# A change to a kernel

A Trainium2 kernel in raw Bass. Each change is traced through the code before it is run; then its result is given, and at the end why.

## The inputs

From the reference program:

~~~python
D_MODEL = 1024
BATCH = 1
SEQ = 256
DEPTH = 1
GRID_W = 64
CTX_LEN = 256
N_MIXERS = 4
N_MOD = 6
EPS = 1e-6
FFN_HIDDEN = -(-8 * D_MODEL // (3 * 256)) * 256
GLA_HEADS = 4
GLA_QK = D_MODEL // 2
GLA_VD = D_MODEL
GLA_DK = GLA_QK // GLA_HEADS
GLA_DV = GLA_VD // GLA_HEADS
GLA_RANK = 16
GLA_GATE_NORM = 16.0
GLA_CHUNK = 64
GLA_IN = 2 * GLA_QK + GLA_VD + D_MODEL + 2 * GLA_RANK
HY_SHORT = 3
HY_BANDS = 16
HY_EMB = 1 + 2 * HY_BANDS
HY_FILTER_DIM = 64
HY_DECAY_TARGET = 1e-2
HY_FAST_DECAY = 0.3
HY_SLOW_DECAY = 1.5
ML_HEADS = 4
ML_INNER = 2 * D_MODEL
ML_DH = ML_INNER // ML_HEADS
ML_BLOCK = 4
ML_NBLOCKS = ML_INNER // ML_BLOCK
ML_CONV = 3
ML_CHUNK = 64
S5_GROUP = 16
S5_GROUPS = D_MODEL // S5_GROUP
S5_STATE = 64
S5_DT_MIN = 1e-3
S5_DT_MAX = 1e-1
N_GLA = (DEPTH + 3) // N_MIXERS
N_HY = (DEPTH + 2) // N_MIXERS
N_ML = (DEPTH + 1) // N_MIXERS
N_S5 = DEPTH // N_MIXERS
CHUNK = 64
A_HEADS = 8
A_DK = 128
A_DV = 128
A_CONV = 4
A_W = A_HEADS * A_DV
B_HEADS = 16
def setup_inputs(seed=0):
    out = dict(first_inputs(seed))
    for name, value in second_inputs(seed + 1).items():
        if name != "x":
            out[name + "_2"] = value
    return out
def setup_inputs(seed=0):
    import zlib
    import numpy as np
    out = dict(_drawn_inputs(seed))
    spreads = {}
    factors = {'gla_norm_g': 5.529,
     'b_ada_2': 3.086,
     'b_gate_2': 8.0,
     'a_log_2': 5.908,
     'norm_a_2': 8.0,
     'rel_bias_2': 5.005,
     'ln1_b_2': 2.781,
     'b_conv_ffn_2': 7.932,
     'ln2_b_2': 2.849}
    for name, (base, spread) in spreads.items():
        noise = np.random.default_rng([zlib.crc32(name.encode()), seed]).standard_normal(out[name].shape)
        drawn = base * np.exp(spread * noise) if base else spread * noise
        out[name] = jnp.asarray(drawn.astype(out[name].dtype))
    for name, factor in factors.items():
        out[name] = (out[name] * factor).astype(out[name].dtype)
    return out
~~~

## The kernel

This version passes the check below. Parts that the changes do not touch are left out, as marked.

~~~python
from contextlib import ExitStack
import concourse.bass as bass
from concourse import mybir
import numpy as np
F32 = mybir.dt.float32
F32R = mybir.dt.float32r
I32 = mybir.dt.int32
ALU = mybir.AluOpType
ACT = mybir.ActivationFunctionType
AX_X = mybir.AxisListType.X
P = 128
D = 1024
KT = D // P
T = 256
# ... lines 15 to 20 left out
DH, DDK = 8, 128
# ... lines 22 to 63 left out
ADDED = [p for p, name in enumerate(SOLVE) if name in ("T2", "T4", "T8", "W")]
# ... lines 65 to 82 left out
def two_blocks(nc, panels, x, ctx_x, columns, c_rows, w_glr, w_gate, w_beta_a, head_rows, rel_bias, out):
    _, first, stream = plan_stream()
    place = {entry: n for n, entry in enumerate(stream)}
    with ExitStack() as ctx:
        def sb(name, shape, dt=F32, scope=ctx):
            return scope.enter_context(nc.sbuf_tensor(name, shape, dt))
        signals = {}
        def S(name):
            if name not in signals:
                signals[name] = ctx.enter_context(nc.semaphore(name))
            return signals[name]
        PB = ctx.enter_context(nc.psum_tensor("panel_banks", [P, TURNS, 512], F32))
        MB = ctx.enter_context(nc.psum_tensor("work_banks", [P, 4, 512], F32))
        raw = sb("raw", [P, RAW, HALF])
        whi = sb("w_hi", [P, PARTS, HALF], F32R)
        wlo = sb("w_lo", [P, PARTS, HALF], F32R)
        xt = sb("x_t", [P, KT, T])
        cols = sb("columns", [P, NCOL])
        ident = sb("ident", [P, P])
        ones = sb("ones", [P, T])
        twice_diag = sb("twice_diag", [P, P])
        cwide = sb("c_wide", [P, D])
        modc = sb("mod_cols", [P, 48, 2])
        mod2 = sb("mod2_cols", [P, 48])
        cact = sb("c_act", [P, 2, 8])
        sc_a = sb("scale_a", [P, 2, 8])
        gcol = sb("gate_cols", [P, 8])
        rs = sb("rs", [P, 512])
        eps = sb("eps", [P, 4])
        m16t, m16, d32, d64 = (rs[:, n * P:n * P + P] for n in range(4))
        dec = sb("g_decay", [P, 8, 4])
        ends = sb("g_ends", [P, 8])
        above = rs[:, T:T + P]
        below = rs[:, T + P:T + 2 * P]
# ... lines 117 to 123 stand in the diff
            hhi = sb("act_hi", [P, 16, T], F32R, scope)
            hlo = sb("act_lo", [P, 16, T], F32R, scope)
        sb("under_hi", [P, KT, T])
        bq = sb("band_q", [P, KT, T])
        sb("under_lo", [P, KT, T])
        bk = sb("band_k", [P, KT, T])
        def arena(name, size, scope):
            tensor, at = sb(name, [P, size], F32, scope), [0]
            def take(*shape, at_=None):
                n = int(np.prod(shape))
                start = at[0] if at_ is None else at_
                if at_ is None:
                    at[0] += n
                assert start + n <= size, (name, start + n, size)
                names = "abcd"[:len(shape)]
                view = tensor[:, start:start + n]
                if len(shape) > 1:
                    view = view.rearrange(f"p ({' '.join(names)}) -> p {' '.join(names)}",
                                          **{k: v for k, v in zip(names, shape)})
                return view
# ... lines 144 to 146 left out
        with ExitStack() as scope:
# ... lines 148 to 152 left out
            g_x = take(8, 2 * T)
            g_a = take(GH, 4, T, at_=take.at[0] - 4096)
            e_at = take.at[0]
# ... lines 156 to 158 left out
            g_soft = take(8, 2 * T)
            g_k3 = take(8, T, at_=e_at + 4096)
            g_q3 = take(8, T, at_=e_at + 6144)
            s_at = take.at[0]
# ... lines 163 to 170 stand in the diff
            mod_rows = take(8, 256, at_=GH * T)[0:4]
            row_sum = ends[0:4, 0:2]
            h1 = take(KT, 2 * T, at_=s_at)
            g_sq = take(GH, 2, T, at_=e_at + 2048)
            g_rs = take(GH, T, at_=e_at + 4096)
            assert s_at + 4096 <= WORK
        with ExitStack() as scope:
            fhi = sb("hidden_hi", [P, FT, T], F32R, scope)
            cparts = fhi[:, 0, 0:32].rearrange("p (a b) -> p a b", b=4)
            flo = sb("hidden_lo", [P, FT, T], F32R, scope)
# ... lines 181 to 189 left out
        with ExitStack() as scope:
            take = arena("mix_work", WORK, scope)
            m_at = take.at[0]
            qkv = take(24, T)
            zs = take(KT, T)
            kb = take(DH, T)
            eg = take(DH, T)
            vb = take(2, D)
            rs2 = vb.rearrange("p a b -> p (a b)")
            dm = take(DH, 384)
# ... lines 200 to 203 left out
            s_a, s_n, s_nt, s_u = ([take(8, P, at_=t_at + 1024 * n), take(8, P, at_=m_at + at)]
                                   for n, at in enumerate((10240 + 1024, 8192, 8192 + 1024, 10240)))
            a21 = take(8, P, at_=t_at + 4096)
            vn.append(take(D, at_=t_at))
# ... lines 208 to 214 stand in the diff
            bv = take(2, D, at_=m_at + 2048)
            bx = take(BH, T, at_=m_at + 8192)
            bp = take(2, 384, at_=m_at + 12288)
            bpt = take(2, 384, at_=m_at + 13056)
            bst = take(2, 8, at_=m_at + 13824)
            ga = take(16, T, at_=m_at + 14336)
            ya = take(KT, T, at_=m_at + 18432)
            yb = take(KT, T, at_=m_at + 20480)
            ob = take(KT, T, at_=m_at + 22528)
        rows_dram = nc.dram_tensor("delta_rows", (DH, 2 * T), F32)
        block = ctx.enter_context(nc.Block())
        @block.sync
        def _(sp):
# ... lines 228 to 243 left out
        def _(pool):
# ... lines 245 to 256 left out
            step(pool.memset(ones[:], 1.0))
            step(pool.memset(ident[:], 0.0))
            keep(ident[:], ALU.not_equal, 0, [[-1, P]], 1, 1.0)
# ... lines 260 to 269 left out
            step(pool.memset(twice_diag[:], 1.0))
            keep(twice_diag[:], ALU.not_equal, 0, [[-1, P]], 1, 2.0)
            step(pool.memset(eps[:, 0:1], EPS_RMS))
            step(pool.memset(eps[:, 1:2], EPS_LN))
# ... lines 274 to 282 stand in the diff
            step(pool.memset(above, 1.0))
            keep(above, ALU.is_ge, -1, [[-1, P]], 1)
            step(pool.memset(below, 1.0))
            keep(below, ALU.is_ge, -1, [[1, P]], -1)
# ... lines 287 to 291 left out
            for n, b in enumerate((0, 2)):
                pool.wait_ge(S("decay_diff"), n + 1)
                o = dm[:, :, b * P:b * P + P]
                pool.affine_select(out=o, in_=o, compare_op=ALU.is_ge, fill=NEG, base=0, pattern=[[0, DH], [1, P]],
                                   channel_multiplier=-1).then_inc(S("decay_masked"), 1)
        @block.tensor
        def _(pe):
# ... lines 299 to 303 left out
            def open_half(j, h):
                pe.wait_ge(S("parts_ready"), 2 * j + h + 1)
            def take_turn():
                t = turn[0]
                turn[0] += 1
                if t >= TURNS:
                    pe.wait_ge(S("panel_evacuated"), t - TURNS + 1)
                return t % TURNS
            def three_pass(out_, weights, moving, start, stop):
                (a_hi, a_lo), (b_hi, b_lo) = weights, moving
                for p, (a, b) in enumerate(((a_hi, b_hi), (a_hi, b_lo), (a_lo, b_hi))):
# ... lines 315 to 317 left out
            def quarter(j, h, m, b, x_unit, nf=1, ready=None):
                o = PB[:, b[m], :] if nf == 2 else PB[:, b[0], m * T:m * T + T]
                for k in range(4 * h, 4 * h + 4):
                    w0 = k % 4 * 256 + m * P
                    if ready and m == 0:
                        pe.wait_ge(S(ready), k + 1)
                    ins = three_pass(o, tuple(w[:, w0:w0 + P] for w in parts_of(j, k)),
                                     tuple(v[:, x_unit(k):x_unit(k) + nf, :] for v in (hhi, hlo)),
                                     start=(k == 0 and (nf == 2 or m == 0)), stop=(k == KT - 1))
                if m:
                    ins.then_inc(S("multiplied"), 1)
            def panel(j, x_unit, nf=1, ready=None):
                b = [take_turn() for _ in range(nf)]
                for h in range(2):
                    open_half(j, h)
                    for m in range(2):
                        quarter(j, h, m, b, x_unit, nf, ready)
# ... lines 335 to 349 left out
            def row_product(a):
                if a >= TURNS:
                    pe.wait_ge(S("rows_read"), a - TURNS + 1)
                for h in range(2):
# ... lines 354 to 361 left out
                    else:
                        v = 2 * SPLIT_ROWS.index(a) + h
                        pe.wait_ge(S("rows_lower"), v + 1)
                        for k in range(4):
                            for n, w in enumerate((whi, wlo)):
# ... lines 367 to 370 left out
            def turn_rows(q):
                for a in (2 * q, 2 * q + 1):
                    pe.wait_ge(S("rows_read"), a + 1)
                    for m in range(2):
                        o = MB[:, (q + 1) % 4, 4 * (a % 2) + 2 * m:4 * (a % 2) + 2 * m + 2]
                        rows = slice(m * P, m * P + P)
                        if a in WHOLE_ROWS:
                            ins = pe.transpose(o, mod_rows[0:2, a, rows], ident[0:2, 0:2])
                        else:
                            ins = pe.matmul(o, mod_rows[:, a, rows], row_sum, start=True, stop=True)
# ... lines 381 to 386 left out
            for k in range(4):
                ins = pe.matmul(MB[:, 0, :], ones[:, 0:P], sq1[:, k, :], start=(k == 0), stop=(k == 3))
# ... lines 389 to 401 left out
            pair = lambda k: 2 * k
            j = 0
            panel(j, pair, 2, "h1_lo")
            j += 1
# ... lines 406 to 421 stand in the diff
                j += 1
            def ctx_scores():
                pe.wait_ge(S("gate_biased"), 8)
                pe.wait_ge(S("ctx_keys"), 1)
# ... lines 426 to 431 left out
            def lat_scores():
                pe.wait_ge(S("lat_keys"), 1)
                for h in range(GH):
                    pe.wait_ge(S("ctx_weights"), h + 1)
                    for n, (key, query) in enumerate(((g_k1[:, h, 0:P], g_q1[:, h, 0:P]), (g_k2[:, 0, h, :], g_q2[:, 0, h, :]),
# ... lines 437 to 456 left out
            def gla_norm(h):
                pe.wait_ge(S("gla_squares"), h + 1)
                for v in range(2):
                    ins = pe.matmul(PB[:, h // 2, (h % 2) * T:(h % 2) * T + T], ones[:, 0:P], g_sq[:, h, v, :],
# ... lines 461 to 463 left out
            for i in range(4):
# ... lines 465 to 475 left out
                token_panel(j, pair, [(0, 0), (0, P), (1, 0), (1, P)])
# ... lines 477 to 506 left out
            for i in range(22):
                panel(j, single, ready=None if i else "h2_lo")
                j += 1
            def project_hidden(j, first_turn, name):
                turn[0] = first_turn
                banks = {}
                def part(f, m):
                    if m // 2 not in banks:
                        banks[m // 2] = take_turn()
# ... lines 516 to 519 left out
                def tile(f, ms):
                    open_half(j, f % 2)
                    pe.wait_ge(S(name), f + 1)
                    for m in ms:
                        ins = part(f, m)
                    return ins
                for i in range(11):
# ... lines 527 to 535 left out
                    else:
                        for n in range(2):
                            open_half(j, n)
                            pe.wait_ge(S(name), f + n + 1)
                        for m in range(KT):
                            for n in range(2):
                                ins = part(f + n, m)
# ... lines 543 to 550 left out
            for r in range(4):
                norm_part("squares", 8, r, sq2)
            for i in range(12):
                panel(j, single, ready=None if i else "h3_lo")
# ... lines 555 to 574 stand in the diff
                                    start=True, stop=True)
                ins.then_inc(S("qk_sums"), 1)
            filled, held = [0], []
            def fill(step):
                while filled[0] < FILL.get(step, 0):
                    q = filled[0]
                    if q % 4 == 0:
                        held[:] = [take_turn()]
                    if q % 2 == 0:
                        open_half(j + q // 4, q // 2 % 2)
                    if not 48 <= q < 64:
                        quarter(j + q // 4, q // 2 % 2, q % 2, held, single)
# ... lines 587 to 592 left out
            pe.wait_ge(S("tok_ready"), 1)
# ... lines 594 to 600 left out
            for r, (rhs, tj, ti) in enumerate(((kb, 0, 0), (kb, 1, 1), (kb, 0, 1), (qkv, 0, 0), (qkv, 1, 1), (qkv, 0, 1))):
# ... lines 602 to 605 left out
                for h in range(DH):
# ... lines 607 to 610 left out
            def solve_step(t, p):
# ... lines 612 to 625 left out
                for m in range(8):
                    if p < 15:
                        o = MB[:, 2 * t + m // 4, (m % 4) * P:(m % 4) * P + P]
                        if lhs is None:
                            ins = pe.transpose(o, (u if p == 0 else tt)[:, m, :], ident[:])
# ... lines 631 to 713 left out
            def band_out(h):
                pe.wait_ge(S("probs_turned"), h + 1)
                r = slice(BDH * (h % 2), BDH * (h % 2) + BDH)
                if h % 4 == 0:
                    out_bank[:] = [take_turn()]
                o = PB[r, out_bank[0], (h // 2 % 2) * T:(h // 2 % 2) * T + T]
                vcols = slice(h * BDH, h * BDH + BDH)
# ... lines 721 to 735 left out
            for _ in range(4):
                panel(j, upper)
                j += 1
            pe.wait_ge(S("ob_lo"), 1)
            for _ in range(4):
                panel(j, single)
                j += 1
            for i in range(4):
                panel(j, upper, ready=None if i else "merged_lo")
# ... lines 745 to 750 left out
            for i in range(22):
                panel(j, single, ready=None if i else "h4_lo")
# ... lines 753 to 760 left out
        def _(act):
            def exp_table():
                act.preload_act_table_set("natural_log_exp_and_others")
            act.dma_start(cols[:], columns).then_inc(S("columns_landed"), 16)
            act.dma_start(xt[:], x).then_inc(S("x_landed"), 16)
            act.dma_start(xc, ctx_x).then_inc(S("ctx_landed"), 16)
# ... lines 767 to 773 stand in the diff
                steps[0] += 1
                ins.then_inc(S("act_step"), 1)
                act.wait_ge(S("act_step"), steps[0])
            def upper_half(v):
                while done[0] <= min(v, 2 * N_SPLIT - 1):
# ... lines 779 to 793 left out
            def factor(out_, sums, n, which, name):
                then(act.activation(out_, sums, ACT.Ln, scale=1.0 / n, bias=eps[:, which:which + 1]))
                act.activation(out_, out_, ACT.Exp, scale=-0.5).then_inc(S(name), 1)
# ... lines 797 to 818 left out
            def h1_upper(q):
                for k in (2 * q, 2 * q + 1):
                    for s in range(2):
                        act.wait_ge(S("h1_scaled"), 2 * k + s + 1)
                        o = h1[:, k, s * T:s * T + T]
                        ins = act.activation(o, o, ACT.Identity, bias=modc[:, k, s:s + 1])
                    ins.then_inc(S("h1_ready"), 1)
                for k in (2 * q, 2 * q + 1):
                    act.wait_ge(S("h1_ready"), k + 1)
                    act.activation(hhi[:, 2 * k:2 * k + 2, :].rearrange("p a b -> p (a b)"), h1[:, k, :], ACT.Copy)\
# ... lines 829 to 858 left out
            def pair(b):
# ... lines 860 to 866 left out
            for d in range(2):
                x4, e4 = (v[:, 4 * d:4 * d + 4, :] for v in (g_x, g_soft))
                act.wait_ge(S("gate_biased"), 4 * d + 4)
                then(act.activation(e4, x4, ACT.Abs))
                then(act.activation(e4, e4, ACT.Exp, scale=-1.0))
                act.activation(e4, e4, ACT.Ln, bias=eps[:, 2:3]).then_inc(S("gate_soft"), 1)
            def decays(d):
                act.wait_ge(S("cumulated"), d + 1)
                q4, k4, dec4 = g_q1[:, 4 * d:4 * d + 4, :], g_k1[:, 4 * d:4 * d + 4, :], dec[:, 4 * d:4 * d + 4, :]
                act.activation(k4, q4, ACT.Exp, scale=-1 / 16).then_inc(S("gate_exp"), 1)
# ... lines 877 to 885 left out
            for i in range(2):
                decays(i)
                product(j)
                act.activation(g_q[:, 2 * i:2 * i + 2, :], pair(bank()), ACT.Copy).then_inc(S("panel_evacuated"), 1)
                upper_parts(j + 2)
                j += 1
            for i in range(4):
                product(j)
                act.activation(g_r[:, 2 * i:2 * i + 2, :], pair(bank()), ACT.Silu).then_inc(S("panel_evacuated"), 1)
# ... lines 895 to 905 left out
            for h in range(GH):
                act.wait_ge(S("ctx_scores"), h + 1)
                act.activation(g_a[:, h, 2:4, :], pair(MB[:, h, :]), ACT.Copy).then_inc(S("ctx_weights"), 1)
            for i in range(4):
# ... lines 910 to 918 left out
                if i == 0:
                    for h in range(GH):
                        act.wait_ge(S("lat_scores"), h + 1)
                        act.activation(g_a[:, h, 0:2, :], pair(MB[:, h, :]), ACT.Copy).then_inc(S("lat_weights"), 1)
# ... lines 923 to 944 left out
            def evacuate_scaled(b, r, scale):
                act.activation(sq2[:, 2 * r:2 * r + 2, :], pair(b), ACT.Square).then_inc(S("squares"), 1)
# ... lines 947 to 959 left out
            def flat(v):
                return v.rearrange("p a b -> p (a b)")
# ... lines 962 to 972 left out
            upper_tiles("h2_scaled", lambda k: h2[:, k, :], "h2_hi", bias=lambda k: modc[:, 24 + k, 0:1])
# ... lines 974 to 995 left out
            for r in range(4):
                hidden_out(0, r)
                b = bank()
                act.activation(sq2[:, 2 * r:2 * r + 2, :], pair(b), ACT.Square).then_inc(S("squares"), 1)
                for m in range(2):
                    f = 2 * r + m
                    ins = act.activation(y1[:, f, :], b[:, m * T:m * T + T], ACT.Identity, scale=gcol[:, f:f + 1])
                ins.then_inc(S("panel_evacuated"), 1)
            act.wait_ge(S("norm_sum"), 4)
# ... lines 1005 to 1016 stand in the diff
                b = bank()
                for m in range(2):
                    ins = act.activation(cy[:, i % 2, m, :], b[:, m * T:m * T + T], ACT.Identity,
                                         scale=col("conv_a_2", 72 + 2 * i + m))
                ins.then_inc(S("conv_begun"), 1)
                upper_parts(j + 2)
                if i == 0:
                    delta_rows()
                act.wait_ge(S("conv_done"), i + 1)
                act.activation(qkv[:, 2 * i:2 * i + 2, :], cy[:, i % 2, :, :], ACT.Silu)\
# ... lines 1027 to 1035 stand in the diff
                if i in (6, 10):
                    n = i // 10
                    act.wait_ge(S("panel_evacuated"), first["qkv"][1] + 4 * n + 4)
                    act.activation(sq3[:, 8 * n:8 * n + 8, :], qkv[:, 8 * n:8 * n + 8, :], ACT.Square)\
                        .then_inc(S("qk_squares"), 1)
                j += 1
            taken = [0]
            def tend(step):
                while 2 * taken[0] + 2 <= tended(step):
                    g = taken[0]
                    upper_half(2 * j + g + PARTS)
                    if g % 2 and g < 32:
# ... lines 1048 to 1051 left out
                        act.activation(dst, pair(bank()), ACT.Copy, scale=BDH ** -0.5 if i // 4 == 1 else 1.0)\
# ... lines 1053 to 1057 left out
            act.activation(rs2, all_banks, ACT.Ln, bias=eps[:, 0:1]).then_inc(S("sums_read"), 1)
            act.wait_ge(S("sums_read"), 1)
            act.activation(rs2, rs2, ACT.Exp, scale=-0.5).then_inc(S("qk_factor"), 1)
            tend("k_sums")
            act.wait_ge(S("qk_sums"), 2)
            act.activation(rsq, all_banks, ACT.Ln, bias=eps[:, 0:1]).then_inc(S("sums_read"), 1)
            act.wait_ge(S("decay_diff"), 3)
            act.wait_ge(S("decay_masked"), 2)
            act.activation(flat(dm), flat(dm), ACT.Exp).then_inc(S("decay_exp"), 1)
            act.wait_ge(S("sums_read"), 2)
            act.activation(rsq, rsq, ACT.Exp, scale=-0.5).then_inc(S("qk_factor"), 1)
# ... lines 1069 to 1071 left out
            for p in range(len(SOLVE)):
                for t in range(2):
                    dst = {"A": s_a, "N2": s_u, "N2T": s_n, "N4": s_nt, "N4T": s_u, "N8": s_n, "T": s_nt, "U": s_u}\
                        .get(SOLVE[p])
                    if dst:
                        act.wait_ge(S(f"solve_product{t}"), p + 1)
                        if p < 15:
                            ins = act.activation(flat(dst[t]), flat(MB[:, 2 * t:2 * t + 2, :]), ACT.Copy)
# ... lines 1080 to 1093 left out
            for c, name in enumerate(("begun", "corrected")):
                act.wait_ge(S("corrected"), c + 1)
                act.activation(vn[c], flat(MB[:, 0:2, :]), ACT.Copy).then_inc(S("v_new"), 1)
# ... lines 1097 to 1105 left out
            for b in range(4):
                act.wait_ge(S("delta_out"), b + 1)
                act.activation(odq[:, 2 * b:2 * b + 2, :], pair(MB[:, b, :]), ACT.Square).then_inc(S("delta_squares"), 1)
# ... lines 1109 to 1114 left out
            def evacuate_gates(i):
                act.wait_ge(S("multiplied"), 2 * (j + 16 + i) + 2)
                b = bank()
                for m in range(2):
                    ins = act.activation(ga[:, 2 * i + m, :], b[:, m * T:m * T + T], ACT.Identity,
                                         bias=col("b_gate_2", 2 * i + m))
# ... lines 1121 to 1127 left out
            for h in range(BH):
# ... lines 1129 to 1138 left out
                if h % 4 == 3:
                    act.wait_ge(S("band_out"), h + 1)
                    act.activation(ob[:, 2 * g:2 * g + 2, :], pair(bank()), ACT.Copy).then_inc(S("panel_evacuated"), 1)
# ... lines 1142 to 1146 left out
            act.activation(flat(hhi[:, 8:16, :]), flat(od), ACT.Copy).then_inc(S("oa_hi"), 1)
# ... lines 1148 to 1153 left out
            act.activation(flat(hhi[:, 0:8, :]), flat(ob), ACT.Copy).then_inc(S("ob_hi"), 1)
# ... lines 1155 to 1171 left out
            for i in range(4):
                product(j)
                b = bank()
                for m in range(2):
                    f = 2 * i + m
                    ins = act.activation(y3[:, f, :], b[:, m * T:m * T + T], ACT.Identity,
                                         scale=mod2[:, 16 + f:17 + f])
# ... lines 1179 to 1181 left out
            def layer_norm(count, name, dst, done_name):
                act.wait_ge(S("ln_sum"), count)
                act.activation(rs[:, 0:T], MB[:, 0, 0:T], ACT.Copy, scale=1.0 / D).then_inc(S("ln_mean"), 1)
# ... lines 1185 to 1202 left out
            for i in range(22):
                product(j)
                b = bank()
                for m in range(2):
                    ins = act.activation(f_u[:, i % 2, m, :], b[:, m * T:m * T + T], ACT.Identity,
                                         scale=col("conv_ffn_2", 88 + 22 * m + i),
                                         bias=col("b_conv_ffn_2", 22 * m + i))
# ... lines 1210 to 1222 left out
            for r in range(4):
                hidden_out(1, r)
                b = bank()
                for m in range(2):
                    f = 2 * r + m
                    ins = act.activation(y3[:, f, :], b[:, m * T:m * T + T], ACT.Identity,
                                         scale=mod2[:, 40 + f:41 + f])
# ... lines 1230 to 1232 left out
        def _(dve):
            done = [0]
            steps = [0]
            def then(ins):
                steps[0] += 1
                ins.then_inc(S("dve_step"), 1)
                dve.wait_ge(S("dve_step"), steps[0])
# ... lines 1240 to 1250 left out
            def flat(v):
                return v.rearrange("p a b -> p (a b)")
# ... lines 1253 to 1259 left out
            def accumulate_half():
# ... lines 1261 to 1267 left out
                dve.tensor_tensor_reduce(raw[:, u % RAW, :], raw[:, u % RAW, :], cwide[:], 1.0, 0.0,
                                         ALU.mult, ALU.add, dst).then_inc(S("accumulated"), 1)
# ... lines 1270 to 1273 left out
            dve.tensor_tensor(row_sum, ident[0:4, 0:2], ident[0:4, 2:4], ALU.add)
# ... lines 1275 to 1281 left out
            then(ins)
            dve.tensor_tensor(sq1[:, 0:4, 0:T], sq1[:, 0:4, 0:T], sq1[:, 4:8, 0:T], ALU.add).then_inc(S("squares_folded"), 1)
            dve.wait_ge(S("input_squares"), 2)
            dve.tensor_tensor(sq1[:, 0:4, T:2 * T], sq1[:, 0:4, T:2 * T], sq1[:, 4:8, T:2 * T], ALU.add)\
# ... lines 1286 to 1292 left out
            def h1_scale(q):
                f = 2 * q
                dve.wait_ge(S("rows_turned"), q + 1)
                for n in range(2):
                    ins = dve.tensor_tensor(modc[:, 8 * n + f:8 * n + f + 2, :],
                                            MB[:, (q + 1) % 4, 4 * n:4 * n + 4].rearrange("p (a b) -> p a b", b=2),
                                            over_tokens(col("mod_b", 8 * n + f, 2), 2), ALU.add)
                ins.then_inc(S("mods_read"), 1)
                dve.wait_ge(S("mods_read"), q + 1)
                for n in range(2):
                    ins = dve.scalar_tensor_tensor(sc_a[:, n, f:f + 2], modc[:, 8 + f:10 + f, n], 1.0, col("norm_g", f, 2),
                                                   ALU.add, ALU.mult)
                then(ins)
                dve.wait_ge(S("norm_factor"), 1)
                for k in (f, f + 1):
                    for n in range(2):
                        dve.scalar_tensor_tensor(h1[:, k, n * T:n * T + T], (xt[:], xc)[n][:, k, :],
                                                 sc_a[:, n, k:k + 1], rs[:, n * T:n * T + T], ALU.mult, ALU.mult)\
                            .then_inc(S("h1_scaled"), 1)
            def h1_lower(q):
                for k in (2 * q, 2 * q + 1):
                    dve.wait_ge(S("h1_hi"), k + 1)
                    lower(flat(hlo[:, 2 * k:2 * k + 2, :]), h1[:, k, :], flat(hhi[:, 2 * k:2 * k + 2, :]), "h1_lo")
# ... lines 1316 to 1322 left out
            lower_rows(7)
            h1_scale(2)
            lower_parts(0)
            h1_lower(2)
# ... lines 1327 to 1340 stand in the diff
                x4, e4 = flat(g_x[:, 4 * d:4 * d + 4, :]), flat(g_soft[:, 4 * d:4 * d + 4, :])
                then(dve.scalar_tensor_tensor(x4, x4, 0.0, e4, ALU.min, ALU.subtract))
                x4 = x4 if d == 0 else x4[:, ::-1]
                then(dve.tensor_tensor_scan(x4, resets, x4, 0.0, ALU.mult, ALU.add))
                lower_half(6 + d)
                lat = g_x[:, 4 * d:4 * d + 4, 0:T].rearrange("p h (t c) -> p h t c", c=P)
# ... lines 1347 to 1354 left out
                dve.tensor_scalar(ends[:, 4 * d:4 * d + 4], g_x[:, 4 * d:4 * d + 4, T + end], 1 / 16, None, ALU.mult)\
# ... lines 1356 to 1363 left out
            then(ins)
            lower_parts(5)
            dve.wait_ge(S("panel_evacuated"), first["gla_r"][1])
            for d in range(2):
                q4 = g_q1[:, 4 * d:4 * d + 4, :]
                ins = dve.scalar_tensor_tensor(flat(q4), flat(q4), GDK ** -0.5, flat(g_q), ALU.mult, ALU.mult)
            then(ins)
# ... lines 1371 to 1389 left out
            for b, mask in ((0, above), (1, below)):
                dve.wait_ge(S("other_scores"), b + 1)
                diag = g_a[:, :, b, b * P:b * P + P]
                then(dve.copy_predicated(diag, over_tiles(mask.bitcast(I32), GH),
# ... lines 1394 to 1443 left out
            def add_normed(r):
                dve.wait_ge(S("dve_step"), steps[0])
                dve.tensor_tensor(group(xt, r), group(xt, r), group(y1, r), ALU.add).then_inc(S("x_new"), 1)
# ... lines 1447 to 1452 left out
            then(dve.scalar_tensor_tensor(sc_a[:, 0, :], modc[:, 32:40, 0], 1.0, col("norm_g", 16, 8),
                                          ALU.add, ALU.mult))
# ... lines 1455 to 1461 left out
            staggered(lambda k: dve.scalar_tensor_tensor(h2[:, k, :], xt[:, k, :], sc_a[:, 0, k:k + 1],
                                                         rs[:, 0:T], ALU.mult, ALU.mult)
                      .then_inc(S("h2_scaled"), 1),
                      lambda k: lower_tile(k, h2[:, k, :], "h2", bias=modc[:, 24 + k, 0:1]))
# ... lines 1466 to 1484 left out
            for i in range(11):
# ... lines 1486 to 1489 left out
                if i == 1:
                    dve.wait_ge(S("accumulated"), 48)
                    then(dve.tensor_tensor(modc[:, 40:48, 0], modc[:, 40:48, 0], col("mod_b", 40, 8), ALU.add))
                    dve.tensor_tensor(gcol[:], modc[:, 40:48, 0], col("norm_g", 24, 8), ALU.mult)\
                        .then_inc(S("gains_ready"), 1)
                    then(dve.tensor_tensor(mod2[:, 0:16], mod2[:, 0:16], col("b_ada_2", 0, 16), ALU.add))
                    then(dve.tensor_scalar(sc_a[:, 1, :], mod2[:, 8:16], 1.0, None, ALU.add))
            dve.wait_ge(S("panel_evacuated"), first["qkv"][1])
            def make_h3(k):
                if k % 2 == 0:
                    normed(4, k // 2)
                    add_normed(k // 2)
                    dve.wait_ge(S("x_new"), 5 + k // 2)
                dve.tensor_scalar(h3[:, k, :], xt[:, k, :], sc_a[:, 1, k:k + 1], mod2[:, k:k + 1],
                                  ALU.mult, ALU.add).then_inc(S("h3_ready"), 1)
# ... lines 1505 to 1520 stand in the diff
                                  rows[:, :, P - 1:P].to_broadcast([DH, 2, P]), rows, ALU.subtract)\
                    .then_inc(S("rows_ready"), 1)
            t0 = first["qkv"][1]
            for i in range(12):
# ... lines 1525 to 1527 left out
                for s in range(1, 4):
                    for m in range(2):
                        o = cy[:, i % 2, m, s:T]
                        ins = dve.scalar_tensor_tensor(o, b[:, m * T:m * T + T - s],
                                                       col("conv_a_2", 24 * (3 - s) + 2 * i + m), o,
                                                       ALU.mult, ALU.add)
                    if s < 3:
                        then(ins)
                ins.then_inc(S("conv_done"), 1)
                lower_parts(j + 2)
                if i == 0:
# ... lines 1539 to 1545 stand in the diff
                while 2 * taken[0] + 2 <= tended(step):
                    lower_half(2 * j + taken[0] + PARTS)
                    taken[0] += 1
            dve.wait_ge(S("rows_spread"), 32)
            dve.wait_ge(S("tok_ready"), 1)
            dve.wait_ge(S("panel_evacuated"), first["z"][1])
            for b, ti, tj, row, op in ((0, 0, 0, 0, ALU.subtract), (2, 1, 1, 0, ALU.subtract), (1, 1, 0, 2, ALU.add)):
# ... lines 1553 to 1556 left out
            dve.tensor_tensor(flat(kc), flat(kc), rs2, ALU.mult).then_inc(S("qk_normed"), 1)
            dve.wait_ge(S("qk_normed"), 1)
            dve.tensor_tensor(flat(kb), flat(kb), flat(kc), ALU.mult).then_inc(S("kb_ready"), 1)
            tend("k_sums")
            dve.wait_ge(S("qk_factor"), 2)
            dve.scalar_tensor_tensor(flat(qkv[:, 0:8, :]), flat(qkv[:, 0:8, :]), DDK ** -0.5, rsq,
# ... lines 1563 to 1569 left out
            for r, (dst, decay) in enumerate(((s_u[0], blocks[0]), (s_u[1], blocks[2]), (a21, blocks[1]),
# ... lines 1571 to 1578 left out
            then(ins)
            for t in range(2):
                ins = dve.tensor_tensor(tt_[:, 8 * t:8 * t + 8, :], s_nt[t], over_tiles(ident[:], 8), ALU.add)
            then(ins)
            for p, name in enumerate(SOLVE):
                for t in range(2):
# ... lines 1585 to 1589 left out
                    if p in ADDED:
                        dve.wait_ge(S(f"solve_product{t}"), p + 1)
                        op = ALU.subtract if name == "W" else ALU.add
# ... lines 1593 to 1613 left out
            dve.tensor_tensor(vb[:, 1, :], vb[:, 1, :], flat(MB[:, 2:4, :]), ALU.subtract).then_inc(S("rhs_ready"), 1)
# ... lines 1615 to 1660 left out
            def merge(i):
                dve.wait_ge(S("panel_evacuated"), first["branch_b"][1] + i + 1)
                then(dve.tensor_tensor(group(yb, i), group(yb, i), ga[:, 8 + 2 * i:10 + 2 * i, :], ALU.mult))
                dve.tensor_tensor(group(ya, i), group(ya, i), group(yb, i), ALU.add).then_inc(S("merged"), 1)
# ... lines 1665 to 1692 left out
            dve.tensor_tensor(mod2[:, 16:40], mod2[:, 16:40], col("b_ada_2", 16, 24), ALU.add).then_inc(S("mod2_ready"), 1)
# ... lines 1694 to 1711 left out
            def h4(k):
                dve.wait_ge(S("x3_ready"), k + 1)
                dve.tensor_scalar(h2[:, k, :], xt[:, k, :], sc_a[:, 1, k:k + 1], mod2[:, 24 + k:25 + k],
                                  ALU.mult, ALU.add).then_inc(S("h4_ready"), 1)
# ... lines 1716 to 1814 left out
~~~

## The check

Each version is built for the chip and then run in the instruction-level simulator with its race detector on. The run must end, and the outputs must be finite and agree with the reference within bounds. A version can fail by a data race, a semaphore race, a deadlock, NaN or inf, wrong values, a read of memory that it has not written, or a refusal by the build. The simulator fills memory that was never written with NaN and refuses most reads of bytes that still belong to an earlier tile.

## Change 1, to the kernel above

~~~diff
--- before.py
+++ after.py
@@ -117,7 +117,7 @@
         mod_flat = modc[:].rearrange("p a b -> p (a b)")
         gl_tok = mod_flat[:, 0:48].rearrange("p (a b c) -> p a b c", a=3, b=2)
         w_ba = sb("w_beta_a", [P, KT, 16])
-        hrow = sb("head_rows", [DH, 2])
+        hrow = sb("head_rows", [40, 2])[32:40]
         def col(name, i=0, n=1):
             return cols[:, COL[name] + i:COL[name] + i + n]
         with ExitStack() as scope:
@@ -163,8 +163,8 @@
             g_q2 = take(2, GH, P)
             g_k2 = take(2, GH, P)
             g_o = take(GH, 2, T)
-            wgp = take(8 * P, at_=e_at)[0:32, :]
-            glr = take(2 * T, at_=e_at + 1024)[0:32, :]
+            wgp = take(8 * P, at_=e_at)
+            glr = take(P, at_=e_at + 1024)
             wgl = take(KT, 32, at_=e_at + 1536)
             xc = take(KT, T, at_=e_at + 2048)
             sq1 = take(KT, 2 * T, at_=e_at + 4096)
@@ -208,7 +208,8 @@
             sq3 = take(16, T, at_=t_at)
             h3 = take(KT, T, at_=m_at + 10240)
             cy = take(2, 2, T, at_=m_at + 17408)
-            hm = take(8, T, at_=m_at + 18432)[0:DH]
+            hm = take(8, T, at_=m_at + 18432)
+            hb, hm = hm[0:DH], hm[32:40]
             vt_ = qkv[:, 16:24, :]
             od = take(DH, T, at_=m_at + 4096)
             odq = take(DH, T, at_=m_at)
@@ -274,9 +275,10 @@
             step(pool.memset(eps[:, 2:3], 1.0))
             step(pool.memset(wgp, 0.0))
             assert made[0] == CONSTANTS, made[0]
-            for d in range(2):
-                pool.dma_start(wgp[16 * d:16 * d + 16, 512 * d:512 * d + 512], w_gate[d])\
-                    .then_inc(S("gate_w_landed"), 16)
+            for g in range(4):
+                for d in range(2):
+                    pool.dma_start(wgp[32 * g + 16 * d:32 * g + 16 * d + 16, 512 * d:512 * d + 512], w_gate[d])\
+                        .then_inc(S("gate_w_landed"), 16)
             pool.wait_ge(S("h1_lo"), KT)
             step(pool.memset(resets, 1.0))
             step(pool.memset(resets.rearrange("p (a b) -> p a b", b=T)[:, :, 0], 0.0))
@@ -406,16 +408,30 @@
             pe.wait_ge(S("wgl_landed"), 16)
             pe.wait_ge(S("mods_read"), 4)
             for k in range(KT):
-                ins = pe.matmul(MB[0:32, 0, :], wgl[:, k, :], h1[:, k, :], start=(k == 0), stop=(k == KT - 1))
-            ins.then_inc(S("glr_sum"), 1)
-            pe.wait_ge(S("gate_w_landed"), 32)
+                for g in range(4):
+                    ins = pe.matmul(MB[32 * g:32 * g + 32, 0, 0:P], wgl[:, k, :], h1[:, k, g * P:g * P + P],
+                                    start=(k == 0), stop=(k == KT - 1))
+                    if k == KT - 1:
+                        ins.then_inc(S("glr_sum"), 1)
+            def gate_products(d):
+                for i in range(4):
+                    for g in range(4):
+                        rows = slice(32 * g, 32 * g + 32)
+                        c = (4 * d + i) * P
+                        ins = pe.matmul(MB[:, g, i * P:i * P + P], wgp[rows, c:c + P], glr[rows, :], start=True, stop=True)
+                        if i == 3:
+                            ins.then_inc(S("gate_sum"), 1)
+            pe.wait_ge(S("gate_w_landed"), 128)
             pe.wait_ge(S("glr_ready"), 1)
-            for i in range(8):
-                if i >= 3:
-                    pe.wait_ge(S("gate_biased"), i - 2)
-                pe.matmul(MB[:, i % 3, :], wgp[:, i * P:i * P + P], glr, start=True, stop=True)\
-                    .then_inc(S("gate_sum"), 1)
-            panel(j, pair, 2)
+            gate_products(0)
+            b = [take_turn() for _ in range(2)]
+            for h in range(2):
+                open_half(j, h)
+                for m in range(2):
+                    quarter(j, h, m, b, pair, 2)
+                if h == 0:
+                    pe.wait_ge(S("gate_biased"), 4)
+                    gate_products(1)
             j += 1
             for _ in range(6):
                 panel(j, pair)
@@ -555,20 +571,21 @@
                 j += 1
                 if i == 4:
                     pe.wait_ge(S("rows_ready"), 1)
-                    for n in range(3):
+                    for n, (rows, r) in enumerate(((hm, 32), (hb, 0), (hm, 32))):
                         for t in range(2):
-                            ins = pe.transpose(MB[:, 0, (n * 2 + t) * DH:(n * 2 + t) * DH + DH],
-                                               hm[:, n, t * P:t * P + P], ident[0:DH, 0:DH])
+                            ins = pe.transpose(MB[:, n % 2, (n * 2 + t) * DH:(n * 2 + t) * DH + DH],
+                                               rows[:, n, t * P:t * P + P], ident[r:r + DH, r:r + DH])
                     ins.then_inc(S("tok_rows"), 1)
                 if i:
                     continue
                 pe.wait_ge(S("small_landed"), 32)
                 pe.wait_ge(S("norm_factor"), 4)
-                for part in range(2):
-                    for k in range(KT):
-                        ins = pe.matmul(MB[0:DH, 0, part * T:part * T + T], w_ba[:, k, part * 8:part * 8 + 8],
+                for k in range(KT):
+                    for part in range(2):
+                        ins = pe.matmul(MB[32 * part:32 * part + DH, 0, 0:T], w_ba[:, k, part * 8:part * 8 + 8],
                                         h3[:, k, :], start=(k == 0), stop=(k == KT - 1))
-                ins.then_inc(S("beta_a_sum"), 1)
+                        if k == KT - 1:
+                            ins.then_inc(S("beta_a_sum"), 1)
             def qk_norm(part):
                 for b in range(4):
                     ins = pe.matmul(MB[:, b, :], ones[:, 0:P], sq3[:, part * 8 + 2 * b:part * 8 + 2 * b + 2, :],
@@ -767,7 +784,7 @@
             act.dma_start(cwide[:], bass.AP(c_rows.tensor, 0, [[0, P], [1, D]])).then_inc(S("c_landed"), 16)
             act.dma_start(wgl, w_glr).then_inc(S("wgl_landed"), 16)
             act.dma_start(w_ba[:], w_beta_a).then_inc(S("small_landed"), 16)
-            act.dma_start(hrow[:], head_rows).then_inc(S("small_landed"), 16)
+            act.dma_start(hrow, head_rows).then_inc(S("small_landed"), 16)
             done = [0]
             steps = [0]
             def then(ins):
@@ -1005,12 +1022,12 @@
             factor(rs[:, 0:T], MB[:, 0, 0:T], D, 0, "norm_factor")
             upper_tiles("h3_ready", lambda k: h3[:, k, :], "h3_hi")
             def delta_rows():
-                act.wait_ge(S("beta_a_sum"), 1)
-                act.activation(hm[:, 1, :], MB[0:DH, 0, 0:T], ACT.Exp, scale=-1.0)
-                act.activation(hm[:, 4, :], MB[0:DH, 0, T:2 * T], ACT.Abs, bias=hrow[:, 1:2]).then_inc(S("rows_act"), 1)
+                act.wait_ge(S("beta_a_sum"), 2)
+                act.activation(hb[:, 1, :], MB[0:DH, 0, 0:T], ACT.Exp, scale=-1.0)
+                act.activation(hm[:, 4, :], MB[32:40, 0, 0:T], ACT.Abs, bias=hrow[:, 1:2]).then_inc(S("rows_act"), 1)
                 act.wait_ge(S("rows_act"), 1)
                 then(act.activation(hm[:, 4, :], hm[:, 4, :], ACT.Exp, scale=-1.0))
-                act.activation(hm[:, 4, :], hm[:, 4, :], ACT.Ln, bias=eps[0:DH, 2:3])
+                act.activation(hm[:, 4, :], hm[:, 4, :], ACT.Ln, bias=eps[32:40, 2:3])
                 act.activation(hrow[:, 0:1], hrow[:, 0:1], ACT.Exp).then_inc(S("rows_act"), 1)
             for i in range(12):
                 product(j)
@@ -1027,9 +1044,10 @@
                     .then_inc(S("panel_evacuated"), 1)
                 if i == 3:
                     act.wait_ge(S("rows_ready"), 1)
-                    act.dma_start(rows_dram[:, :], flat(hm[:, 0:2, :])).then_inc(S("rows_stored"), 16)
+                    act.dma_start(rows_dram[:, 0:T], hm[:, 0, :]).then_inc(S("rows_stored"), 16)
+                    act.dma_start(rows_dram[:, T:2 * T], hb[:, 1, :]).then_inc(S("rows_stored"), 16)
                 if i == 5:
-                    act.wait_ge(S("rows_stored"), 16)
+                    act.wait_ge(S("rows_stored"), 32)
                     for n, dst in enumerate((eg, kb)):
                         act.dma_start(dst, bass.AP(rows_dram, n * T, [[0, P], [2 * T, DH], [1, T]]))\
                             .then_inc(S("rows_spread"), 16)
@@ -1327,14 +1345,17 @@
             h1_scale(3)
             h1_lower(3)
             lower_parts(1)
-            dve.wait_ge(S("glr_sum"), 1)
-            dve.tensor_copy(glr, MB[0:32, 0, :]).then_inc(S("glr_ready"), 1)
+            dve.wait_ge(S("glr_sum"), 4)
+            dve.tensor_copy(glr, MB[:, 0, 0:P]).then_inc(S("glr_ready"), 1)
             lower_half(4)
-            for i in range(8):
-                dve.wait_ge(S("gate_sum"), i + 1)
-                dve.tensor_scalar(g_x[:, i, :], MB[:, i % 3, :], col("gla_b_gate", i), None, ALU.add)\
-                    .then_inc(S("gate_biased"), 1)
+            def gate_bias(d):
+                dve.wait_ge(S("gate_sum"), 4 * d + 4)
+                for i in range(4):
+                    dve.tensor_scalar(g_x[:, 4 * d + i, :].rearrange("p (a b) -> p a b", a=4), MB[:, :, i * P:i * P + P],
+                                      col("gla_b_gate", 4 * d + i), None, ALU.add).then_inc(S("gate_biased"), 1)
+            gate_bias(0)
             lower_parts(2)
+            gate_bias(1)
             dve.wait_ge(S("constants"), GLA_CONSTANTS)
             for d in range(2):
                 dve.wait_ge(S("gate_soft"), d + 1)
@@ -1505,16 +1526,16 @@
             staggered(make_h3, lambda k: lower_tile(k, h3[:, k, :], "h3"), behind=1)
             def delta_rows():
                 dve.wait_ge(S("rows_act"), 1)
-                then(dve.tensor_scalar(hm[:, 1, :], hm[:, 1, :], 1.0, None, ALU.add))
-                dve.reciprocal(hm[:, 1, :], hm[:, 1, :])
-                dve.tensor_scalar(hm[:, 3, :], MB[0:DH, 0, T:2 * T], hrow[:, 1:2], 0.0, ALU.add, ALU.max)
+                then(dve.tensor_scalar(hb[:, 1, :], hb[:, 1, :], 1.0, None, ALU.add))
+                dve.reciprocal(hb[:, 1, :], hb[:, 1, :])
+                dve.tensor_scalar(hm[:, 3, :], MB[32:40, 0, 0:T], hrow[:, 1:2], 0.0, ALU.add, ALU.max)
                 dve.wait_ge(S("rows_act"), 2)
                 then(dve.tensor_scalar(hrow[:, 0:1], hrow[:, 0:1], -1.0, None, ALU.mult))
                 then(dve.tensor_tensor(hm[:, 5, :], hm[:, 3, :], hm[:, 4, :], ALU.add))
                 then(dve.tensor_scalar(hm[:, 3, :], hm[:, 5, :], hrow[:, 0:1], None, ALU.mult))
                 for t in range(2):
                     ts = slice(t * P, t * P + P)
-                    ins = dve.tensor_tensor_scan(hm[:, 0, ts], ones[0:DH, 0:P], hm[:, 3, ts], 0.0, ALU.mult, ALU.add)
+                    ins = dve.tensor_tensor_scan(hm[:, 0, ts], ones[32:40, 0:P], hm[:, 3, ts], 0.0, ALU.mult, ALU.add)
                 then(ins)
                 rows = hm[:, 0, :].rearrange("p (c t) -> p c t", t=P)
                 dve.tensor_tensor(hm[:, 2, :].rearrange("p (c t) -> p c t", t=P),
@@ -1539,7 +1560,9 @@
                     delta_rows()
                 if i == 5:
                     dve.wait_ge(S("tok_rows"), 1)
-                    dve.tensor_copy(mod_flat[:, 0:48], MB[:, 0, 0:48]).then_inc(S("tok_ready"), 1)
+                    dve.tensor_copy(mod_flat[:, 16:32], MB[:, 1, 16:32])
+                    dve.tensor_copy(mod_flat[:, 0:48].rearrange("p (a b) -> p a b", a=3)[:, 0::2, :],
+                                    MB[:, 0, 0:48].rearrange("p (a b) -> p a b", a=3)[:, 0::2, :]).then_inc(S("tok_ready"), 1)
                 j += 1
             taken = [0]
             def tend(step):
~~~

### Trace

1. The diff in order.
- `hrow` becomes partitions 32:40 of a [40, 2] tensor.
- `wgp` becomes [128, 1024]. `glr` becomes [128, 128] at e_at+1024.
- The `hm` block splits into `hb` (0:8) and `hm` (32:40).
- Pool issues 8 DMAs into `wgp`, so `gate_w_landed` totals 128.
- PE: the low-rank product is split over four column groups of MB bank 0 (`glr_sum` 4). Gate products are split over four row groups and banks 0..3 (`gate_sum` 4 per direction). The second direction sits inside the nf=2 panel.
- The row transposes use banks 0 and 1. The beta/a products use partitions 0:8 and 32:40 of bank 0 (`beta_a_sum` 2).
- ACT: the hrow DMA, `delta_rows`, and two stores with `rows_stored` 32.
- DVE: `glr` copy, `gate_bias`, `delta_rows`, and a split copy into `mod_flat`.

2. Weights. `step(pool.memset(wgp, 0.0))` now zeroes all partitions and `step` precedes the DMAs. For g=0, d=0 the target is rows 0:16, columns 0:512. For g=2, d=1 it is rows 80:96, columns 512:1024. The last is rows 112:128, columns 512:1024. Eight times 16 is 128, and PE waits for exactly 128. Sharing one semaphore is harmless because only the full total is awaited.

3. Extent. `wgp` spans e_at..+1024, `glr` +1024..+1152, `wgl` +1536..+1792, `xc` starts at +2048. Could partitions 32..127 hold another live tenant? Lines 156 to 158 are not shown. The printed partition-limited tenant, `mod_rows`, is at 1024..3072 and is finished at `mods_read` 4. A full-height tenant would already have met the old `wgp` on partitions 0:32. `glr` shrinks in columns.

4. Low-rank product. For k=0, g=0..3 writes `MB[32g:32g+32, 0, 0:P]` from `h1[:, k, gP:gP+P]`, with start in each. Four groups are open in one bank. Does one start clear another's bits? The Trainium skill (PSUM) gives the zero region as bank × written quadrants, and M=32 at 32g is one quadrant, so the groups are independent. At k=7 each increments `glr_sum`, giving 4. These are column tiles sharing full rows, so the row-tile hazard is absent. DVE waits 4, then copies [128,128]. Row 32g+r holds rank r for tokens gP onward.

5. Gate products. d=0, i=0, g=0: weights `wgp[0:32, 0:128]`, moving `glr[0:32, :]`, output `MB[:, 0, 0:128]`. Middle: i=2, g=1 gives `wgp[32:64, 256:384]`, bank 1 columns 256:384. Last, d=1, i=3, g=3: `wgp[96:128, 896:1024]`, bank 3 columns 384:512. Row tile g always writes bank g, so two row tiles never share a bank. Start partition 96 is among the 0/32/64/96 tile positions that the skill's TensorE page lists. A later start in the same bank clears bits but not data, and each output is a single matmul.

6. Bank 0 is overwritten after `glr_ready`. Banks 1..3 were last used by `turn_rows` (q=0,1,2 in banks 1,2,3), which DVE has read by `mods_read` 4. Bank 3 is a new target and that wait covers it.

7. Bias. `gate_bias(0)` waits 4 and reads `MB[:, :, iP:iP+P]` as [P,4,128]. The destination is `g_x[:, i, :]` split a=4, b=128, so chunk g lands at tokens gP. Shapes and order agree. It raises `gate_biased` to 4. PE waits 4 before `gate_products(1)`. `gate_bias(1)` waits 8 and raises 8. `ctx_scores`, the next printed user of MB, waits for 8. ACT's waits of `4 * d + 4` are met by 4 and 8.

8. Is there a cycle around `lower_parts(2)` between the two bias calls? The altered panel is j=1, since `panel(j, pair, 2, "h1_lo")` took j=0. It needs `parts_ready` up to 4, and `lower_parts(0)` and `lower_parts(1)` come before on DVE. So PE finishes panel 1 with only `gate_biased` 4, and needs nothing from `lower_parts(2)`. That call needs ACT's upper halves 4 and 5. ACT blocks on `gate_biased` 8 in its d=1 trip; if its work for panel 2 followed that, a cycle would exist. Lines 860 to 866, which sit before that loop, are left out. The printed `upper_parts(j + 2)` habit puts panel 2's parts after product 0, and nothing printed places them after the loop. No cycle is shown.

9. Does ACT's early `g_soft` write hit `wgp` or `glr` before d=1 reads them? It starts at `gate_biased` 4. In the old order products 4..7 could also still be pending at that value, so the allowed overlap in time is unchanged, and an overlay there would have raced already. DVE's scans follow `gate_bias(1)`.

10. Panel 1's accumulation is interrupted by writes to MB only; its sums are in PB. Turns and `multiplied` counts equal those of `panel`.

11. Beta/a. The two groups write `MB[0:8,0,0:T]` and `MB[32:40,0,0:T]`, in different quadrants, so interleaved starts do not meet. `beta_a_sum` becomes 2 and ACT waits 2. ACT reads both, and its second read increments `rows_act`. DVE waits for that before reading bank 0, so no two engines are in the bank together.

12. Partitions in `delta_rows`. `hb[:, 1]` matches MB 0:8. `hm`, `hrow`, `eps[32:40]`, `ones[32:40]` and MB[32:40] all begin at 32. The DVE pairs `hm`/`hm` and `ones`/`hm` share a quadrant. `eps`, `ones` and `ident` are filled on all partitions. `hrow` is landed by `small_landed` 32, which PE awaits before the products.

13. Stores. `hm[:, 0]` goes to DRAM columns 0:256, `hb[:, 1]` to 256:512. Both follow `rows_ready`, whose increment comes after the reciprocal on the DVE queue. The wait is 32. The spread reads offset n*T with row pitch 2T, so `eg` and `kb` get the same rows as before.

14. Transposes. n=0: `hm`, r=32, bank 0 columns 0:16. n=1: `hb`, r=0, bank 1 columns 16:32. n=2: `hm`, bank 0 columns 32:48. Row tiles 1 and 0 may overlap in time but use different banks. `ident[32:40, 32:40]` is an identity. `rows_ready` orders the earlier bank 0 reads. Bank 1's last printed use is the attention scores, read long before. Matmuls complete in program order, so one increment serves.

15. DVE copies bank 1 16:32, then `0::2` of a three-way split gives 0:16 and 32:48 from bank 0. All 48 columns are written. `tok_ready` is on the second copy of a FIFO engine. The inputs are complete because of `tok_rows`.

16. Weighing. The riskiest new access is the row-tiled gate product into banks 0..3. It is closed by bank index g equal to the row tile, by `gate_biased` 4 before reuse, and by 8 before `ctx_scores`. What remains is the unseen ACT order around `lower_parts(2)` and the builder's view of operands starting at 96. No printed line leads to a failure, so the forecast is a pass.

Verdict before the run: it passes the check (chance of passing: 80 in 100).

### Result

The version passed the check. It also gave the right result on a Trainium2 chip.

## Why change 1 passed

A near version failed with a data race:

~~~text
PsumBankConflict: PSUM bank conflict (core 0): PE WRITE(work_banks) and the earlier PE WRITE(work_banks) both use PSUM bank 4, partitions 0-31, and nothing orders them: the earlier instruction is PE instruction #3086 and engine PE is only synchronized with PE instructions through #2988. PSUM collision: two Tensor Engine matmuls from different row tiles (stationary operands at SBUF partitions 32 and 0, tiling mode 32x128) write the same PSUM bank quadrant (partitions 0-127 and 0-127) without ordering. The PE array runs different row tiles of one tiling mode concurrently; on trn2 this is NRT error 1004 (PSUM_COLLISION) at 4 or more fp32 columns per matmul and silently wrong sums at 1-2 columns [cut]
~~~

From that version to this one:

~~~diff
--- before.py
+++ after.py
@@ -574,5 +574,5 @@
                     for n, (rows, r) in enumerate(((hm, 32), (hb, 0), (hm, 32))):
                         for t in range(2):
-                            ins = pe.transpose(MB[:, 0, (n * 2 + t) * DH:(n * 2 + t) * DH + DH],
+                            ins = pe.transpose(MB[:, n % 2, (n * 2 + t) * DH:(n * 2 + t) * DH + DH],
                                                rows[:, n, t * P:t * P + P], ident[r:r + DH, r:r + DH])
                     ins.then_inc(S("tok_rows"), 1)
@@ -1561,5 +1561,7 @@
                 if i == 5:
                     dve.wait_ge(S("tok_rows"), 1)
-                    dve.tensor_copy(mod_flat[:, 0:48], MB[:, 0, 0:48]).then_inc(S("tok_ready"), 1)
+                    dve.tensor_copy(mod_flat[:, 16:32], MB[:, 1, 16:32])
+                    dve.tensor_copy(mod_flat[:, 0:48].rearrange("p (a b) -> p a b", a=3)[:, 0::2, :],
+                                    MB[:, 0, 0:48].rearrange("p (a b) -> p a b", a=3)[:, 0::2, :]).then_inc(S("tok_ready"), 1)
                 j += 1
             taken = [0]
~~~

Splitting `hm` puts its head rows at partitions 32:40 and `hb` at 0:8. The transposes for n=0 and n=2 therefore read partition 32, and n=1 reads partition 0. These are different row tiles of the PE array, issued with no wait between them.

The rule comes from the message and the PSUM page: matmuls from different row tiles of one tiling mode may run together and must not write one bank quadrant unordered.

The near version wrote all three into `MB[:, 0, ...]`. Its message names `work_banks`, bank 4, and stationary operands at partitions 32 and 0 in mode 32x128. `MB` bank 0 is likely that bank 4. The instruction pair is likely two neighbouring transposes, n=0/n=1 or n=1/n=2, since the message does not name the lines.

Here `MB[:, n % 2, ...]` sends n=0 and n=2, both from row tile 32, to bank 0, and n=1 to bank 1. DVE waits for `tok_rows`, then copies columns 16:32 from bank 1 and 0:16 with 32:48 from bank 0, so all 48 columns arrive.

The gate products obey the same rule: row tile g writes only `MB[:, g, ...]`. The low-rank and beta products keep full-height row tiles and write separate quadrants, so their interleaved starts do not meet.

The trace in hindsight. The forecast was right. Step 14 decided it on the spot where the near version failed: row tiles 1 and 0 "use different banks". Step 15 recounts correctly as 16 + 32 = 48 columns. The final step ranks the gate products as the riskiest access; step 5 closes those by the same rule.



Steps 3, 8 and 9 rested partly on left-out lines: other tenants near `wgp`, ACT's order around `lower_parts(2)`, and the place of `g_soft`. The pass settles the open doubts about a cycle and about operands starting at partition 96 in this build. The chip run gave right results as well.

To carry over. When a change moves the operands of small matmuls or transposes to another start partition, list each one's row tile beside its PSUM bank, and check that unordered ones from different row tiles of one tiling mode never write the same bank quadrant. Then check that the reader collects every column from the bank that now holds it.
